# A change to a kernel

A Trainium2 kernel in Tile. Each change is traced through the code before it is run; then its result is given, and at the end why.

## The inputs

From the reference program:

~~~python
D_MODEL = 1024
BATCH = 1
SEQ = 256
DEPTH = 2
D_MIX = D_MODEL
S5_WIDTH = D_MIX // 2
S5_GROUP_CH = 16
S5_GROUPS = S5_WIDTH // S5_GROUP_CH
S5_STATE = 64
S5_CHUNK = 128
GLA_WIDTH = D_MIX - S5_WIDTH
GLA_HEADS = 4
GLA_DK = GLA_WIDTH // 2
GLA_HEAD_K = GLA_DK // GLA_HEADS
GLA_HEAD_V = GLA_WIDTH // GLA_HEADS
GLA_GATE_RANK = 16
GLA_GATE_TAU = 16.0
GLA_CHUNK = 64
IN_SPLITS = (S5_WIDTH, S5_WIDTH + GLA_DK, S5_WIDTH + 2 * GLA_DK, S5_WIDTH + 2 * GLA_DK + GLA_WIDTH, S5_WIDTH + 2 * GLA_DK + 2 * GLA_WIDTH)
IN_COLS = S5_WIDTH + 2 * GLA_DK + 2 * GLA_WIDTH + GLA_GATE_RANK
D_FF = 7 * D_MODEL // 2
N_EXPERTS = 8
TOP_K = 2
N_DENSE = (DEPTH + 1) // 2
N_MOE = DEPTH // 2
DN_ALPHA = (2.0 * DEPTH) ** 0.25
DN_BETA = (8.0 * DEPTH) ** -0.25
N_MOD = 6
MOD_STD = 0.1
LN_EPS = 1e-5
RMS_EPS = 1e-6
kernel_name = 'hymba_s5_gla_deepnorm_moe_trunk'
~~~

The reference program's inputs, by name, type and shape:

~~~text
x: float32 [1, 256, 1024]
c: float32 [1, 1024]
mod_w: float32 [2, 1024, 6144]
mod_b: float32 [2, 6144]
w_in: float32 [2, 1024, 2064]
w_out: float32 [2, 1024, 1024]
s5_lam_re: float32 [2, 32, 64]
s5_lam_im: float32 [2, 32, 64]
s5_log_dt: float32 [2, 32]
s5_b_re: float32 [2, 32, 64, 16]
s5_b_im: float32 [2, 32, 64, 16]
s5_c_re: float32 [2, 32, 16, 64]
s5_c_im: float32 [2, 32, 16, 64]
s5_d: float32 [2, 512]
s5_w_glu: float32 [2, 512, 512]
s5_b_glu: float32 [2, 512]
gla_w_alpha_up: float32 [2, 16, 256]
gla_b_alpha: float32 [2, 256]
gla_head_gain: float32 [2, 512]
ln_mix_g: float32 [2, 1024]
ln_mix_b: float32 [2, 1024]
ffn_w_gate: float32 [1, 1024, 3584]
ffn_w_up: float32 [1, 1024, 3584]
ffn_w_down: float32 [1, 3584, 1024]
moe_w_router: float32 [1, 1024, 8]
moe_b_router: float32 [1, 8]
moe_w_gate: float32 [1, 8, 1024, 3584]
moe_w_up: float32 [1, 8, 1024, 3584]
moe_w_down: float32 [1, 8, 3584, 1024]
ln_ffn_g: float32 [2, 1024]
ln_ffn_b: float32 [2, 1024]
~~~

## The kernel

This version passes the check below. Parts that the changes do not touch are left out, as marked.

~~~python
import math
from contextlib import ExitStack
import numpy as np
import concourse.bass as bass
import concourse.tile as tile
from concourse import mybir
from concourse._compat import with_exitstack
F32 = mybir.dt.float32
F32R = mybir.dt.float32r
I32 = mybir.dt.int32
AF = mybir.ActivationFunctionType
ALU = mybir.AluOpType
AX = mybir.AxisListType
PSUM = bass.MemoryType.PSUM
P = 128
T = 256
D = 1024
DFF = 3584
NE = 8
ALPHA = 4.0 ** 0.25
LN_EPS = 1e-5
RMS_EPS = 1e-6
LVL = (16, 8, 4, 2, 1, 0)
MAGIC = 1.5 * 2.0 ** 23
# ... lines 25 to 49 left out
    def __getitem__(self, i):
        if not isinstance(i, tuple):
            return list.__getitem__(self, i)
        s = i[1]
        o = s.start // 1024
        return list.__getitem__(self, o)[:, s.start - 1024 * o:s.stop - 1024 * o]
class Trunk:
    def __init__(self, ctx, tc, a):
        self.tc, self.nc, self.a = tc, tc.nc, a
        nc = tc.nc
        self.cst = ctx.enter_context(tc.tile_pool(name="cst", bufs=1))
        self.ring = ctx.enter_context(tc.tile_pool(name="ring", bufs=3))
        self.rings = [self.ring] * 3
        self.nraw = 0
        self.psum = ctx.enter_context(tc.tile_pool(name="psum", bufs=2, space=PSUM))
        self.dbg = a.get("dbg", {})
        cc = self.cst.tile([P, 848], F32, name="cc")
# ... lines 67 to 74 left out
        self.ones = self.cst.tile([P, P], F32, name="ones")
# ... lines 76 to 78 left out
    def bank(self, role):
        return self.psum.tile([P, 512], F32, name="bk" + role, tag="bk" + role)
    def mark(self, label):
        if "marks" in self.a:
            self.a["marks"].append((label, self.nc.get_next_instruction_name()))
    def debug(self, name, ap):
        if name in self.dbg:
            self.nc.sync.dma_start(self.dbg[name], ap)
    def slot(self):
        pool = self.rings[self.nraw % len(self.rings)]
        self.nraw += 1
        return pool.tile([P, 2048], F32, name="raw", tag="raw")
    def raw(self, src):
        t = self.slot()
        self.nc.sync.dma_start(t.rearrange("p (a b) -> p a b", a=src.shape[1]), src)
        return t
    def colunit(self, w, kh, c0, n=512):
        return w[512 * kh:512 * kh + 512, c0:c0 + n].rearrange("(k p) c -> p k c", p=P)
    def rowunit(self, w, r0):
        return w[r0:r0 + 256, :].rearrange("(k p) c -> p k c", p=P)
    def split(self, src, hi, lo):
        nc = self.nc
        nc.scalar.activation(hi, src, AF.Copy)
        nc.vector.tensor_tensor(lo, src, hi.bitcast(F32), op=ALU.subtract)
    def hilo(self, src):
        r = self.raw(src)
        wh, wl = Halves(), Halves()
        for h in range(2):
            wh.append(self.hlp.tile([P, 1024], F32R, name="wh", tag="wh", bufs=4))
            wl.append(self.hlp.tile([P, 1024], F32R, name="wl", tag="wl", bufs=4))
            self.split(r[:, 1024 * h:1024 * h + 1024], wh[h], wl[h])
        return wh, wl
    def load_cols(self, l):
        nc, a = self.nc, self.a
        q = nc.scalar if l == 0 else nc.gpsimd
        rows = self.tp.tile([P, P], F32, name=f"rows{l}", tag="rows")
        col = self.cst.tile([P, 98], F32, name=f"col{l}")
# ... lines 116 to 127 left out
    def init_mod(self):
        nc = self.nc
        cr = self.tp.tile([8, P], F32, name="c_rows")
# ... lines 131 to 134 left out
        ca = self.cst.tile([P, 8], F32, name="c_act")
        nc.scalar.activation(ca, ps[:, 0:8], AF.Silu)
        cz = self.cst.tile([P, 8, 32], F32, name="c_pad")
# ... lines 138 to 140 left out
        self.modc = {l: self.cst.tile([P, 4, 8], F32, name=f"modc{l}") for l in (0, 1)}
        yield
    def mod_units(self, l, which):
        return [self.raw(self.colunit(self.a["mod_w"][l], n % 2, 512 * (2 * which + n // 2))) for n in range(4)]
    def mod_pe(self, l, chunk, row, units):
        nc = self.nc
        ps = self.bank("m")
        for kh in range(2):
            u = units.pop(0) if units else self.raw(self.colunit(self.a["mod_w"][l], kh, 512 * chunk))
            for q in range(4):
                nc.tensor.matmul(ps[32 * q:32 * q + 32, :], self.c_pad[:, 4 * kh + q, :], u[:, 512 * q:512 * q + 512],
                                 start=(kh == 0), stop=(kh == 1), skip_group_check=True, tile_position=(0, 32 * q))
        nc.scalar.activation(row, ps, AF.Copy)
    def mod_dve(self, l, chunk, row, kh):
        nc = self.nc
        u = self.raw(self.colunit(self.a["mod_w"][l], kh, 512 * chunk))
        for q in range(4):
            k = 4 * kh + q
            src = u[:, 512 * q:512 * q + 512]
            if k == 0:
                nc.vector.tensor_scalar(row, src, self.c_act[:, 0:1], None, op0=ALU.mult)
            else:
                nc.vector.scalar_tensor_tensor(row, src, self.c_act[:, k:k + 1], row, op0=ALU.mult, op1=ALU.add)
    def mod(self, l, which, on_pe, units=None):
# ... lines 165 to 167 left out
        if gate:
            g = self.gtp.tile([P, D], F32, name=f"gt{l}{which}", tag="gt")
# ... lines 170 to 172 left out
        rows = [self.modp.tile([P, 512], F32, name="mrow", tag="mrow", bufs=2) for _ in range(2)]
# ... lines 174 to 200 left out
    def vexp(self, x, n, m1, tag):
        nc = self.nc
        V = lambda nm: self.tp.tile([P, n], F32, name=f"ve_{nm}{tag}")
# ... lines 204 to 213 left out
        e2 = self.tp.tile([P, n], I32, name=f"ve_e2{tag}")
# ... lines 215 to 224 left out
    def cmul(self, ore, oim, ar, ai, br, bi, t, eng=None):
        e = eng or self.nc.vector
        e.tensor_tensor(t[0], ar, br, op=ALU.mult)
        e.tensor_tensor(t[1], ai, bi, op=ALU.mult)
        e.tensor_tensor(t[2], ar, bi, op=ALU.mult)
        e.tensor_tensor(t[3], ai, br, op=ALU.mult)
        e.tensor_tensor(ore, t[0], t[1], op=ALU.subtract)
        e.tensor_tensor(oim, t[2], t[3], op=ALU.add)
    def s5_load(self, l):
# ... lines 234 to 236 left out
        rows = tp.tile([64, P], F32, name="s5rows")
# ... lines 238 to 241 left out
        ld = tp.tile([48, 2], F32, name="s5ld")
# ... lines 243 to 246 left out
        crow = tp.tile([P, 2, 4, 64], F32, name="s5crow", tag="s5crow")
# ... lines 248 to 250 left out
    def s5_tables(self, l):
        nc, a, tp = self.nc, self.a, self.tp
        V = nc.vector
# ... lines 254 to 259 left out
        par = tp.tile([P, 4, 16], F32, name="s5par")
# ... lines 261 to 265 left out
        bm = tp.tile([P, 2, 16, 16], F32, name="s5bm", tag="s5bm")
        nc.scalar.activation(bm, pb.rearrange("p (h a j) -> p a j h", h=16, a=2), AF.Copy)
        yield
        cm = tp.tile([P, 2, 16, 16], F32, name="s5cm")
# ... lines 270 to 275 left out
        N16 = lambda nm: tp.tile([P, 16], F32, name="s5_" + nm)
# ... lines 277 to 294 left out
        un = tp.tile([P, 2, 16], F32, name="s5un")
        pw = tp.tile([P, 2, 4, 16], F32, name="s5pw")
# ... lines 297 to 317 left out
        s4 = tp.tile([P, 4, 2, 16], F32, name="s5s4")
# ... lines 319 to 323 left out
        sc = [tp.tile([P, 16, 16], F32, name=f"s5sc{k}") for k in range(4)]
        bb = tp.tile([P, 2, 16, 16], F32, name="s5bb")
# ... lines 326 to 328 left out
        cp = self.tab.tile([P, 2, 16, 4, 32], F32, name="s5cp")
        c0 = tp.tile([P, 2, 16, 32], F32, name="s5c0", tag="s5bm")
        G = nc.gpsimd
        bps = [tp.tile([P, 8, 4, 32], F32, name=f"s5bp{n}") for n in range(2)]
# ... lines 333 to 336 left out
        gc = [tp.tile([P, 16, 16], F32, name=f"s5gc{k}") for k in range(4)]
# ... lines 338 to 341 left out
        nci = tp.tile([P, 16, 16], F32, name="s5nci")
# ... lines 343 to 354 left out
        bst = self.tab.tile([P, 16, 2, P], F32, name="s5bst")
        tri = self.tab.tile([P, 16, 4, 32], F32, name="s5tri")
# ... lines 357 to 391 left out
        e2, e4 = [tp.tile([P, 2, 16], F32, name=f"s5e{n}") for n in (2, 4)]
# ... lines 393 to 397 left out
        rot = self.tab.tile([P, 2, 16, 64], F32, name="s5rot")
# ... lines 399 to 401 left out
        e_4 = self.tab.tile([P, 16], F32, name="s5dec")
# ... lines 403 to 407 left out
        while n < 64:
# ... lines 409 to 418 left out
            if n < 64:
                nx = tp.tile([P, 2, 16], F32, name=f"s5st{n}")
# ... lines 421 to 431 left out
        dg = tp.tile([P, 16, 32], F32, name="s5dg", tag="s5crow")
# ... lines 433 to 438 left out
    def s5_state(self, l, uS):
        nc, wk, V = self.nc, self.wk, self.nc.vector
        t = self.s5
        xr = wk.tile([P, 16, 64], F32, name="s5xr")
        xi = wk.tile([P, 16, 64], F32, name="s5xi")
# ... lines 444 to 447 left out
        for g in range(4):
# ... lines 449 to 455 left out
            sn_ = wk.tile([P, 512], F32, name="s5sn", tag=("glkq", "s5sn")[g // 2], bufs=2)
# ... lines 457 to 460 left out
        for g in range(4):
# ... lines 462 to 471 left out
            tab, tde = [wk.tile([P, 2, 4, 64], F32, name="s5" + n, tag="s5" + n, bufs=1) for n in ("tab", "tde")]
# ... lines 473 to 480 left out
            dq = wk.tile([P, 4, 64], F32, name="s5dq", tag="s5dq", bufs=1)
# ... lines 482 to 484 left out
            vv = wk.tile([P, 2, 4, 64], F32, name="s5vv", tag="s5vv", bufs=1)
# ... lines 486 to 495 left out
    def s5_out(self, l, uS, xr, xi):
# ... lines 497 to 499 left out
        yg = wk.tile([P, 4, T], F32, name="s5yg")
# ... lines 501 to 513 left out
        for i2 in range(2):
            yn = wk.tile([P, 4, 4, 32], F32, name="s5yn", tag="s5tab", bufs=1)
# ... lines 516 to 533 left out
        for i in range(4):
            sg = wk.tile([P, T], F32, name="s5sg", tag=("s5tde", "s5vv")[i % 2], bufs=1)
            nc.scalar.activation(sg, pz[i // 2][:, 256 * (i % 2):256 * (i % 2) + 256], AF.Sigmoid,
                                 bias=self.cols["b_glu", l][:, i:i + 1])
            V.tensor_tensor(sg, yg[:, i, :], sg, op=ALU.mult)
            self.split(sg, self.hh[:, i, :], self.hl[:, i, :])
    def gla_run(self, l, q8, kT, aT, vn, gps):
        self.mark(f"gla{l}")
        nc, wk, V = self.nc, self.wk, self.nc.vector
        wa = wk.tile([16, 256], F32, name="wa")
# ... lines 544 to 548 left out
        S = lambda nm, tag=None, bufs=None: wk.tile([P, 512], F32, name=nm, tag=tag or nm, **({"bufs": bufs} if bufs else {}))
# ... lines 550 to 568 left out
        el = wk.tile([P, 8], F32, name="glel")
# ... lines 570 to 590 left out
        def block32(pb, n, kk, qq):
            for bk in range(8):
                tt, b4 = bk // 4, bk % 4
                for h in range(4):
                    pr, pa = h // 2, h % 2
                    r = slice(64 * pa, 64 * pa + 64)
                    o = 128 * (n % 3) + 64 * pr + 32 * tt
                    nc.tensor.matmul(pb[pa][32 * b4:32 * b4 + 32, o:o + 32], kk[r, pr, 32 * bk:32 * bk + 32],
                                     qq[r, pr, 32 * bk:32 * bk + 32], start=True, stop=True,
                                     tile_position=(64 * pa, 32 * b4))
        rds = []
        for g in range(2):
# ... lines 603 to 615 left out
            for n in range(3 * g, 3 * g + 3):
                kk, qq = level(LVL[n])
                block32(pb, n, kk, qq)
                if n == 5:
                    A = [wk.tile([P, 4, P], F32, name=f"glA{tt}", tag="s5sn", bufs=2) for tt in range(2)]
# ... lines 621 to 623 left out
                if n == 3 * g + 2:
                    for pa in range(2):
                        tm = wk.tile([P, 3, 4, 32], F32, name="gltm", bufs=1)
                        V.tensor_tensor(tm, pb[pa][:, 0:384].rearrange("p (l x i) -> p l x i", l=3, x=4),
                                        self.lmask[:, 3 * g:3 * g + 3, None, :].to_broadcast([P, 3, 4, 32]), op=ALU.mult)
                        rd = wk.tile([P, 2, 2, 32], F32, name=f"glrd{pa}{g}")
# ... lines 630 to 655 left out
        kn = wk.tile([P, 2, 256], F32, name="glkn", tag="s5xi")
        nc.scalar.activation(kn, pk.rearrange("p (t k) -> p t k", t=2), AF.Copy)
        st = wk.tile([P, 3, 2, P], F32, name="glst", tag="s5xr")
# ... lines 659 to 681 left out
        for tt in range(2):
# ... lines 683 to 701 left out
            ms = wk.tile([P, 4], F32, name="glms", tag="glms")
# ... lines 703 to 711 left out
        for tt in range(2):
# ... lines 713 to 715 left out
            xs = slice(128 * tt, 128 * tt + 128)
            self.split(pt.rearrange("p (k t) -> p k t", k=4), self.hh[:, 4:8, xs], self.hl[:, 4:8, xs])
        yield
    def rsqrt(self, x, n, tag):
        nc, V = self.nc, self.nc.vector
        y = self.sm.tile([P, n], F32, name=f"rq_y{tag}", tag=f"rq_y{tag}")
        t = self.sm.tile([P, n], F32, name=f"rq_t{tag}", tag=f"rq_t{tag}")
        V.tensor_scalar(y.bitcast(I32), x.bitcast(I32), -0.5, float(0x5f3759df), op0=ALU.mult, op1=ALU.add)
        for _ in range(3):
            V.tensor_tensor(t, y, y, op=ALU.mult)
            V.scalar_tensor_tensor(t, t, -0.5, x, op0=ALU.mult, op1=ALU.mult)
            V.scalar_tensor_tensor(y, t, 1.5, y, op0=ALU.add, op1=ALU.mult)
        return y
    def mixer(self, l, fill=()):
# ... lines 730 to 750 left out
        uS = wk.tile([P, 16, 64], F32, name="uS")
        uv = uS.rearrange("p (i q) c -> p i q c", q=4)
        def ustack(c, ps):
            if c % 2 == 0:
                return
            both = ubank[c // 2].rearrange("p (c t) -> p c t", c=2)
            for s in range(4):
                for q in range(4):
                    r = slice(32 * (3 - s), 32 * (3 - s) + 32)
                    dst, src = uv[r, c - 1:c + 1, q, :], both[32 * q:32 * q + 32, :, s::4]
                    if c == 1:
                        nc.scalar.activation(dst, src, AF.Copy)
                    else:
                        V.tensor_copy(dst, src)
        q8 = wk.tile([P, 2, T], F32, name="q8")
        kT = wk.tile([P, 2, T], F32, name="kT")
# ... lines 767 to 780 left out
        def qk(c, ps):
            if c < 2:
                nc.scalar.activation(q8[:, c, :], ps, AF.Copy, scale=0.125)
            else:
                nc.scalar.activation(kT[:, c - 2, :], ps, AF.Copy)
        wa = wk.tile([P, 8, 16], F32, name="wlow")
        nc.sync.dma_start(wa, w[:, 2048:2064].rearrange("(k p) c -> p k c", p=P))
        wah, wal = [wk.tile([P, 128], F32R, name=f"wlow{n}") for n in "hl"]
        self.split(wa.rearrange("p k c -> p (k c)"), wah, wal)
        stat(None, 512, 0, ustack)
        self.mark(f"win{l}q")
# ... lines 792 to 794 left out
        aT = wk.tile([16, T], F32, name="aT")
        vn = wk.tile([P, 2, 512], F32, name="vn")
        gps = wk.tile([P, 2, 512], F32, name="gn")
# ... lines 798 to 837 left out
    def norm_rows(self, l, gname, bname):
        g = self.lnp.tile([P, D], F32, name="lng", tag="lng")
        b = self.lnp.tile([P, D], F32, name="lnb", tag="lnb")
        self.nc.sync.dma_start(g, self.a[gname][l:l + 1, :].to_broadcast([P, D]))
        self.nc.sync.dma_start(b, self.a[bname][l:l + 1, :].to_broadcast([P, D]))
        return g, b
    def norm(self, l, ys, which, gb, mod=None, emit=None, hT=None):
# ... lines 845 to 848 left out
        if mod is not None:
# ... lines 850 to 852 left out
            cg = self.sm.tile([P, 8], F32, name="lncg", tag="lncg")
            cb = self.sm.tile([P, 8], F32, name="lncb", tag="lncb")
# ... lines 855 to 857 left out
        ts = ys if mod is None else [self.lnp.tile([P, D], F32, name=f"lnt{tt}") for tt in range(2)]
        mv = self.sm.tile([P, 2, 2], F32, name="lnmv", tag="lnmv")
        ve = self.sm.tile([P, 2], F32, name="lnve", tag="lnve")
        nb = self.sm.tile([P, 2], F32, name="lnnb", tag="lnnb")
        for tt in range(2):
            x, t = self.x[:, tt, :], ts[tt]
            st = self.sm.tile([P, 2, 6], F32, name="lnst", tag="lnst")
# ... lines 865 to 897 left out
    def h_block(self, ts, cg, cb, hT):
        nc, V = self.nc, self.nc.vector
        for k2 in range(4):
# ... lines 901 to 905 left out
            if hT is None:
                o = self.lnp.tile([P, 2, T], F32, name="htmp", tag="htmp", bufs=self.nht)
# ... lines 908 to 916 left out
            if hT is None:
                s = slice(2 * k2, 2 * k2 + 2)
                self.split(o, self.hh[:, s, :], self.hl[:, s, :])
    def ffn(self, i, extra):
        self.mark("ffn")
# ... lines 922 to 925 left out
        def hilo(src):
            r = self.hilo(src)
            next(extra, None)
            return r
# ... lines 930 to 943 left out
        def down(t, hf, mh, ml):
            wh, wl = hilo(self.rowunit(wd, 512 * t + 256 * hf))
            for f2 in range(2):
                for tt in range(2):
                    xs = slice(128 * tt, 128 * tt + 128)
                    for n, (mm, ww) in enumerate(((mh, wh), (mh, wl), (ml, wh))):
                        for h in range(2):
                            s = slice(1024 * f2 + 512 * h, 1024 * f2 + 512 * h + 512)
                            nc.tensor.matmul(ys[tt][h], mm[hf][:, f2, xs], ww[:, s],
                                             start=(t == 0 and hf == 0 and f2 == 0 and n == 0),
                                             stop=(t == 6 and hf == 1 and f2 == 1 and n == 2))
        prev = None
        for t in range(8):
            if t < 7:
                g = proj(wg, t)
                sg = self.fp.tile([P, 4, T], F32, name="sg", tag="sg", bufs=1)
# ... lines 960 to 967 left out
            if t < 7:
                mh, ml = [[self.fp.tile([P, 2, T], F32R, name=f"m{n}{hf}", tag=f"m{n}{hf}", bufs=1) for hf in range(2)] for n in "hl"]
# ... lines 970 to 972 left out
                for hf in range(2):
                    self.split(sg[:, 2 * hf:2 * hf + 2, :], mh[hf], ml[hf])
                prev = (mh, ml)
        for _ in extra:
            pass
        return ys
    def route(self, i):
# ... lines 980 to 982 left out
        wr = mp.tile([P, 8, NE], F32, name="wr")
        nc.gpsimd.dma_start(wr, a["moe_w_router"][i].rearrange("(k p) e -> p k e", p=P))
        br = mp.tile([P, NE], F32, name="br")
        nc.gpsimd.dma_start(br, a["moe_b_router"][i:i + 1, :].to_broadcast([P, NE]))
        B3 = [P, 2, NE]
        t3 = lambda nm: mp.tile(B3, F32, name="rt_" + nm)
        s1 = lambda nm: mp.tile([P, 2], F32, name="rt_" + nm)
        wp = mp.tile([P, 8, 32], F32, name="wrp")
        nc.gpsimd.memset(wp, 0.0)
        nc.gpsimd.tensor_copy(wp[:, :, 0:NE], wr)
        pt = self.bank("m")
        for k in range(8):
            q = k % 4
            nc.tensor.matmul(pt[32 * q:32 * q + 32, 0:T], wp[:, k, :], self.hT[:, k, :], start=(k < 4), stop=(k >= 4),
                             skip_group_check=True, tile_position=(0, 32 * q))
        lt = mp.tile([P, T], F32, name="rt_lt")
        nc.scalar.activation(lt, pt[:, 0:T], AF.Copy)
        lg = t3("lg")
        ps = self.bank("m")
        for tt in range(2):
            nc.tensor.matmul(ps[:, 8 * tt:8 * tt + 8], lt[:, 128 * tt:128 * tt + 128], self.sel8, start=(tt == 0), stop=True,
                             skip_group_check=True)
        V.tensor_tensor(lg, ps[:, 0:16].rearrange("p (t e) -> p t e", t=2), br[:, None, :].to_broadcast(B3), op=ALU.add)
        bc = lambda x: x[:, :, None].to_broadcast(B3)
        rev = self.rev8[:, None, :].to_broadcast(B3)
        def first_max(v, tag):
            m, sel, pk, oh = s1("m" + tag), t3("s" + tag), s1("p" + tag), t3("o" + tag)
            V.tensor_reduce(m, v, axis=AX.X, op=ALU.max)
            V.tensor_tensor(sel, v, bc(m), op=ALU.is_equal)
            V.tensor_tensor(sel, sel, rev, op=ALU.mult)
            V.tensor_reduce(pk, sel, axis=AX.X, op=ALU.max)
            V.tensor_tensor(oh, rev, bc(pk), op=ALU.is_equal)
            return m, oh
        m1, o1 = first_max(lg, "1")
        l2 = t3("l2")
        V.tensor_scalar(l2, o1, -1.0, 1.0, op0=ALU.mult, op1=ALU.add)
        V.tensor_tensor(l2, l2, lg, op=ALU.mult)
        V.scalar_tensor_tensor(l2, o1, -3.0e38, l2, op0=ALU.mult, op1=ALU.add)
        m2, o2 = first_max(l2, "2")
        w1, w2 = s1("w1"), s1("w2")
        V.tensor_tensor(w2, m2, m1, op=ALU.subtract)
        nc.scalar.activation(w2, w2, AF.Exp)
        V.tensor_scalar(w1, w2, 1.0, None, op0=ALU.add)
        V.reciprocal(w1, w1)
        V.tensor_tensor(w2, w2, w1, op=ALU.mult)
        wc, mk = t3("wc"), t3("mk")
        V.tensor_tensor(mk, o1, o2, op=ALU.add)
        V.tensor_tensor(o1, o1, bc(w1), op=ALU.mult)
        V.tensor_tensor(o2, o2, bc(w2), op=ALU.mult)
        V.tensor_tensor(wc, o1, o2, op=ALU.add)
        pr = self.bank("m")
        nc.tensor.matmul(pr[:, 0:8], self.tri, mk[:, 0, :], start=True, stop=False, skip_group_check=True)
        nc.tensor.matmul(pr[:, 8:16], self.tri, mk[:, 1, :], start=False, stop=False, skip_group_check=True)
        nc.tensor.matmul(pr[:, 8:16], self.ones, mk[:, 0, :], start=False, stop=False, skip_group_check=True)
        nc.tensor.matmul(pr[:, 16:24], self.ones, mk[:, 0, :], start=False, stop=False, skip_group_check=True)
        nc.tensor.matmul(pr[:, 16:24], self.ones, mk[:, 1, :], start=False, stop=True, skip_group_check=True)
        pos = t3("pos")
        V.scalar_tensor_tensor(pos, pr[:, 0:16].rearrange("p (t e) -> p t e", t=2), 1.0, mk, op0=ALU.add, op1=ALU.mult)
        V.tensor_scalar(pos, pos, -1.0, None, op0=ALU.add)
        mx = mp.tile([P, 1], F32, name="rt_mx")
        V.tensor_reduce(mx, pr[:, 16:24], axis=AX.X, op=ALU.max)
        over = mp.tile([P, 1], I32, name="rt_over")
        V.tensor_scalar(over, mx, 128.0, None, op0=ALU.is_gt)
        return pos, wc, over
    def onehot(self, pos, oh, first):
        V = self.nc.vector
        for tt in range(2):
            if first:
                V.tensor_scalar(oh[:, tt, :], self.iota, float(first), pos[:, tt, :], op0=ALU.add, op1=ALU.is_equal)
            else:
                V.tensor_scalar(oh[:, tt, :], self.iota, pos[:, tt, :], None, op0=ALU.is_equal)
    def slots(self, oh, wc):
        nc = self.nc
        ps = self.bank("m")
        for tt in range(2):
            nc.tensor.transpose(ps[:, 128 * tt:128 * tt + 128], oh[:, tt, :], self.ident)
        for tt in range(2):
            nc.tensor.matmul(ps[:, 256:257], oh[:, tt, :], wc[:, tt, :], start=(tt == 0), stop=(tt == 1), skip_group_check=True)
        return ps
    def moe_weights(self, i):
        a = self.a
        def sources():
            prev = None
            for e in range(NE):
                for t in range(7):
                    for w in (a["moe_w_gate"][i, e], a["moe_w_up"][i, e]):
                        for kh in range(2):
                            yield self.colunit(w, kh, 512 * t)
                    if prev is not None:
                        yield from down(*prev)
                    prev = (e, t)
            yield from down(*prev)
        def down(e, t):
            for hf in range(2):
                yield self.rowunit(a["moe_w_down"][i, e], 512 * t + 256 * hf)
        def parts():
            for src in sources():
                r = self.raw(src)
                for h in range(2):
                    wh = self.hlp.tile([P, 1024], F32R, name="wh", tag="wh", bufs=4)
                    wl = self.hlp.tile([P, 1024], F32R, name="wl", tag="wl", bufs=4)
                    self.split(r[:, 1024 * h:1024 * h + 1024], wh, wl)
                    yield wh, wl
        self.wgen, self.wq = parts(), []
    def moe_ahead(self, n=1):
        for _ in range(n):
            self.wq += [w for w in [next(self.wgen, None)] if w]
    def moe(self, l, i, routed):
        self.mark("moe")
        nc, V, a, mp = self.nc, self.nc.vector, self.a, self.mp
        sh, sc = self.modc[l][:, 2, :], self.modc[l][:, 3, :]
        pos, wc, over = routed
        acc = [mp.tile([P, D], F32, name=f"acc{tt}") for tt in range(2)]
        gt = self.gt[l, 5]
        mst = ExitStack()
        mw = mst.enter_context(self.tc.tile_pool(name="mw", bufs=1, side="right"))
        xhs = self.hlp.tile([P, 8, T], F32R, name="xh", tag="xh2", bufs=1)
        xls = self.hlp.tile([P, 8, T], F32R, name="xl", tag="xl2", bufs=1)
        side = []
        def step():
            if side and next(side[0], side) is side:
                side.pop(0)
                step()
        def part(mm):
            mm(*self.wq.pop(0))
            self.moe_ahead()
            step()
        G = {}
        def gather(e):
            oh = mw.tile([P, 2, 2, P], F32R, name="oh")
            for j in range(2):
                self.onehot(pos[:, :, e + j:e + j + 1], oh[:, :, j, :], 0)
            for _ in range(3):
                yield
            for j in range(2):
                ps = self.slots(oh[:, :, j, :].bitcast(F32), wc[:, :, e + j:e + j + 1])
                oT = mw.tile([P, T], F32R, name="oT", tag="oT", bufs=4)
                ws = mw.tile([P, 1], F32, name="ws", tag="ws", bufs=4)
                G[e + j] = [x[:, :, 128 * j:128 * j + 128] for x in (xhs, xls)] + [oT, ws]
                yield
                nc.scalar.activation(oT, ps[:, 0:256], AF.Copy)
                nc.scalar.activation(ws, ps[:, 256:257], AF.Copy)
            xg = mw.tile([P, 8, 2, P], F32, name="xg")
            G["xg"] = xg
            for k2 in range(4):
                pg = self.bank("m")
                for kk in range(2):
                    k = 2 * k2 + kk
                    for n, xx in enumerate(self.xs):
                        for tt in range(2):
                            nc.tensor.matmul(pg[:, 256 * kk:256 * kk + 256], xx[:, tt, 128 * k:128 * k + 128],
                                             oh[:, tt].rearrange("p j s -> p (j s)"),
                                             start=(kk == 0 and n == 0 and tt == 0), stop=(n == 1 and tt == 1), skip_group_check=True)
                yield
                for kk in range(2):
                    k = 2 * k2 + kk
                    o, d = pg[:, 256 * kk:256 * kk + 256], xg[:, k].rearrange("p j s -> p (j s)")
                    if k2 % 2:
                        V.tensor_scalar(d, o, sc[:, k:k + 1], sh[:, k:k + 1], op0=ALU.mult, op1=ALU.add)
                    else:
                        nc.scalar.activation(d, o, AF.Identity, bias=sh[:, k:k + 1], scale=sc[:, k:k + 1])
                yield
            xsplit(e)
        def xsplit(e):
            self.split(G["xg"][:, :, e % 2, :], *G[e][0:2])
        def proj(xh, xl):
            ps = self.bank("g")
            for k2 in range(4):
                def mm(wh, wl):
                    for k in range(2):
                        s = slice(512 * k, 512 * k + 512)
                        for n, (xx, ww) in enumerate(((xh, wh), (xh, wl), (xl, wh))):
                            nc.tensor.matmul(ps, xx[:, 2 * k2 + k, :], ww[:, s], start=(k2 == 0 and k == 0 and n == 0),
                                             stop=(k2 == 3 and k == 1 and n == 2))
                yield mm
            yield ps
        def turn(m, mhl):
            pt = self.bank("m")
            for f in range(4):
                nc.tensor.transpose(pt[:, 128 * f:128 * f + 128], m[:, 128 * f:128 * f + 128], self.ident)
            yield
            self.split(pt, *mhl)
            yield
        def down(t, mhl, y):
            mh, ml = mhl
            for f in range(4):
                def mm(wh, wl):
                    for n, (mm, ww) in enumerate(((mh, wh), (mh, wl), (ml, wh))):
                        for h in range(2):
                            nc.tensor.matmul(y[h], mm[:, 128 * f:128 * f + 128], ww[:, 512 * h:512 * h + 512],
                                             start=(t == 0 and f == 0 and n == 0), stop=(t == 6 and f == 3 and n == 2))
                part(mm)
        def scatter(e, y):
            _, _, oT, ws = G[e]
            yp = self.gtp.tile([P, D], F32, name="yp", tag="gt")
            yh, yl = [[mw.tile([P, 512], F32R, name=nm, tag=nm) for _ in range(2)] for nm in ("yh", "yl")]
            for h in range(2):
                s = slice(512 * h, 512 * h + 512)
                V.scalar_tensor_tensor(yp[:, s], y[h], ws, gt[:, s], op0=ALU.mult, op1=ALU.mult)
                yield
            for h in range(2):
                s = slice(512 * h, 512 * h + 512)
                self.split(yp[:, s], yh[h], yl[h])
                for tt in range(2):
                    yield
                    ps = self.bank("m")
                    nc.tensor.matmul(ps, oT[:, 128 * tt:128 * tt + 128], yh[h], start=True, stop=False)
                    nc.tensor.matmul(ps, oT[:, 128 * tt:128 * tt + 128], yl[h], start=False, stop=True)
                    yield
                    o = acc[tt][:, s]
                    if e == 0:
                        V.scalar_tensor_tensor(o, self.x[:, tt, s], ALPHA, ps, op0=ALU.mult, op1=ALU.add)
                    else:
                        V.tensor_tensor(o, o, ps, op=ALU.add)
        def both(xh, xl):
            r = []
            for _ in range(2):
                for v in proj(xh, xl):
                    if callable(v):
                        part(v)
                r.append(v)
                yield v
        with self.tc.manual_schedule(engines={nc.vector.engine, nc.tensor.engine}):
            for _ in gather(0):
                pass
            xsplit(1)
            prev = None
            for e in range(NE):
                for t in range(7):
                    if t == 0 and e and e % 2 == 0:
                        xsplit(e + 1)
                    xh, xl, _, _ = G[e]
                    gu = both(xh, xl)
                    g = next(gu)
                    m = self.modp.tile([P, 512], F32, name="m", tag="mrow", bufs=2)
                    nc.scalar.activation(m, g, AF.Silu)
                    u = next(gu)
                    V.tensor_tensor(m, m, u, op=ALU.mult)
                    mhl = [mw.tile([P, 512], F32R, name=f"m{n}", tag=f"m{n}", bufs=2) for n in "hl"]
                    if prev is not None:
                        down(*prev)
                        if t == 0:
                            side.append(scatter(e - 1, prev[2]))
                    side.insert(0, turn(m, mhl))
                    if t == 0:
                        y = [self.bank("ws"[e % 2]) for _ in range(2)]
                    if t == 3 and e % 2 and e + 1 < NE:
                        side.append(gather(e + 1))
                    prev = (t, mhl, y)
            while side:
                step()
            down(*prev)
            for _ in scatter(NE - 1, y):
                pass
        mst.close()
        self.moe_overflow(l, i, pos, wc, over, acc)
        return acc
    def moe_overflow(self, l, i, pos, wc, over, acc):
        self.mark("ovf")
        nc, V, a, tc = self.nc, self.nc.vector, self.a, self.tc
        sh, sc = self.modc[l][:, 2, :], self.modc[l][:, 3, :]
        gt = self.gt[l, 5]
        from concourse.bass import ds
        wg = a["moe_w_gate"][i].rearrange("e a b -> (e a) b")
        wu = a["moe_w_up"][i].rearrange("e a b -> (e a) b")
        wd = a["moe_w_down"][i].rearrange("e a b -> (e a) b")
        ov = nc.values_load(over[0:1, 0:1], min_val=0, max_val=1)
        with tc.If(ov > 0):
            with tc.tile_pool(name="ovf", bufs=1, side="right") as op:
                cp, cw = op.tile([P, 2, NE], F32, name="ocp"), op.tile([P, 2, NE], F32, name="ocw")
                V.tensor_copy(cp, pos)
                V.tensor_copy(cw, wc)
                with tc.For_i(0, NE, 1) as ei:
                    oh = op.tile([P, 2, P], F32, name="ooh")
                    self.onehot(cp[:, :, 0:1], oh, 128)
                    ps = self.slots(oh, cw[:, :, 0:1])
                    oT = op.tile([P, T], F32, name="ooT")
                    ws = op.tile([P, 1], F32, name="ows")
                    V.tensor_copy(oT, ps[:, 0:256])
                    V.tensor_copy(ws, ps[:, 256:257])
                    xg = op.tile([P, 8, P], F32, name="oxg")
                    for k4 in range(2):
                        pg = self.bank("m")
                        for kk in range(4):
                            k = 4 * k4 + kk
                            for tt in range(2):
                                nc.tensor.matmul(pg[:, 128 * kk:128 * kk + 128], self.x[:, tt, 128 * k:128 * k + 128], oh[:, tt, :],
                                                 start=(kk == 0 and tt == 0), stop=(tt == 1), skip_group_check=True)
                        for kk in range(4):
                            k = 4 * k4 + kk
                            V.tensor_scalar(xg[:, k, :], pg[:, 128 * kk:128 * kk + 128], sc[:, k:k + 1], sh[:, k:k + 1],
                                            op0=ALU.mult, op1=ALU.add)
                    y = [self.bank("w") for _ in range(2)]
                    for t in range(7):
                        gu = []
                        for w in (wg, wu):
                            p = self.bank("g")
                            for kh in range(2):
                                r = op.tile([P, 2048], F32, name="oraw", tag="oraw", bufs=2)
                                nc.sync.dma_start(r.rearrange("p (k c) -> p k c", k=4),
                                                  w[ds(ei * D + 512 * kh, 512), 512 * t:512 * t + 512].rearrange("(k p) c -> p k c", p=P))
                                for k4 in range(4):
                                    k = 4 * kh + k4
                                    nc.tensor.matmul(p, xg[:, k, :], r[:, 512 * k4:512 * k4 + 512], start=(k == 0), stop=(k == 7))
                            gu.append(p)
                        m = op.tile([P, 512], F32, name="om", tag="om")
                        nc.scalar.activation(m, gu[0], AF.Silu)
                        V.tensor_tensor(m, m, gu[1], op=ALU.mult)
                        pt = self.bank("m")
                        for f in range(4):
                            nc.tensor.transpose(pt[:, 128 * f:128 * f + 128], m[:, 128 * f:128 * f + 128], self.ident)
                        mT = op.tile([P, 512], F32, name="omT")
                        V.tensor_copy(mT, pt)
                        for hf in range(2):
                            r = op.tile([P, 2048], F32, name="oraw", tag="oraw", bufs=2)
                            nc.sync.dma_start(r.rearrange("p (k c) -> p k c", k=2),
                                              wd[ds(ei * DFF + 512 * t + 256 * hf, 256), :].rearrange("(k p) c -> p k c", p=P))
                            for f2 in range(2):
                                f = 2 * hf + f2
                                for h in range(2):
                                    nc.tensor.matmul(y[h], mT[:, 128 * f:128 * f + 128],
                                                     r[:, 1024 * f2 + 512 * h:1024 * f2 + 512 * h + 512],
                                                     start=(t == 0 and f == 0), stop=(t == 6 and f == 3))
                    for h in range(2):
                        yw = op.tile([P, 512], F32, name="oyw", tag="om")
                        V.scalar_tensor_tensor(yw, y[h], ws, gt[:, 512 * h:512 * h + 512], op0=ALU.mult, op1=ALU.mult)
                        for tt in range(2):
                            ps = self.bank("m")
                            nc.tensor.matmul(ps, oT[:, 128 * tt:128 * tt + 128], yw, start=True, stop=True)
                            o = acc[tt][:, 512 * h:512 * h + 512]
                            V.tensor_tensor(o, o, ps, op=ALU.add)
                    for cur in (cp, cw):
                        for e in range(NE - 1):
                            V.tensor_copy(cur[:, :, e:e + 1], cur[:, :, e + 1:e + 2])
@with_exitstack
def trunk(ctx: ExitStack, tc: tile.TileContext, a, out):
    nc = tc.nc
    K = Trunk(ctx, tc, a)
    def pool(st, name, bufs=1, side="right"):
        return st.enter_context(tc.tile_pool(name=name, bufs=bufs, side=side, reuse_waits="tile"))
    K.gtp = pool(ctx, "gtp", 2, "left")
    K.modp = pool(ctx, "modp", 2, "left")
    K.sm = pool(ctx, "sm", 2, "left")
    K.x = K.cst.tile([P, 2, D], F32, name="x")
    run = lambda *gens: [None for g in gens for _ in g]
    lay = ExitStack()
    K.hlp = pool(ctx, "hlp", 2, "left")
    def h_tiles():
        K.hh = K.hlp.tile([P, 8, T], F32R, name="hh", tag="xh2", bufs=1)
        K.hl = K.hlp.tile([P, 8, T], F32R, name="hl", tag="xl2", bufs=1)
    K.tab = pool(lay, "tab0")
    K.wka = pool(lay, "wka0")
    with ExitStack() as st:
        K.tp = pool(st, "tp0")
        ringa = pool(st, "ringa", 2)
        K.rings = [K.ring] * 3 + [ringa] * 2
        K.lnp, K.nht = K.tp, 1
        im, lc = K.init_mod(), K.load_cols(0)
        next(im)
        K.s5_load(0)
        u0 = K.mod_units(0, 0)
        next(lc)
        nc.scalar.dma_start(K.x, a["x"][0].rearrange("(t p) d -> p t d", p=P))
        run(im)
        ta = K.s5_tables(0)
        for _ in range(2):
            next(ta)
        m0 = K.mod(0, 0, True, u0)
        next(m0), next(m0)
        run(lc, m0, K.mod(0, 1, True))
        h_tiles()
        K.mark("h0")
        for v in ta:
            if v == "late":
                break
        K.h_block([K.x[:, tt, :] for tt in range(2)], K.modc[0][:, 1, :], K.modc[0][:, 0, :], None)
        mix = K.mixer(0, [K.mod(0, w, True) for w in (2, 3, 4)])
        next(mix)
        K.mark("s5tabb0")
        run(ta)
        K.rings = [K.ring] * 3
        K.nht = 2
    for l in range(2):
        if l:
            K.wka = pool(lay, "wka1")
            mix = K.mixer(1, [K.mod(1, 5, True)])
            next(mix)
        K.wk = pool(lay, f"wk{l}")
        run(mix)
        lay.close()
        nxt = ExitStack()
        if l == 0:
            K.tab = pool(nxt, "tab1")
            st = ExitStack()
            ringb = pool(st, "ringb", 2)
            K.rings = [K.ring] * 3 + [ringb] * 2
        else:
            st = ExitStack()
            K.mp = pool(st, "mp")
        ys = K.w_out(l)
        if l:
            ringb = pool(st, "ringc", 7)
            K.rings = [K.ring] * 3 + [ringb] * 7
            K.moe_weights(0)
            K.moe_ahead(2)
        with ExitStack() as st2:
            K.lnp = pool(st2, f"lnp{l}")
            h_tiles()
            K.hT = None if l == 0 else K.lnp.tile([P, 8, T], F32, name="hT")
            K.norm(l, ys, 2, K.norm_rows(l, "ln_mix_g", "ln_mix_b"), mod=(l, 2), hT=K.hT)
            if l:
                K.xs = [K.mp.tile([P, 2, D], F32R, name=f"x{n}") for n in "hl"]
                for tt in range(2):
                    K.split(K.x[:, tt, :], K.xs[0][:, tt, :], K.xs[1][:, tt, :])
                K.moe_ahead(2)
                routed = K.route(0)
# ... lines 1399 to 1406 left out
            def extras():
                lc = K.load_cols(1)
                next(lc)
                yield from K.mod(0, 5, True)
                yield from lc
                ta = K.s5_tables(1)
                for w in (0, 1, 2, 3, 4):
                    for _ in K.mod(1, w, w == 2):
                        yield
                        if next(ta, 0) is None:
                            yield
                yield from ta
# ... lines 1419 to 1438 left out
_INS = ['x', 'c', 'mod_w', 'mod_b', 'w_in', 'w_out', 's5_lam_re', 's5_lam_im', 's5_log_dt', 's5_b_re', 's5_b_im',
# ... lines 1440 to 1442 left out
def kernel(**inputs):
# ... lines 1444 to 1450 left out
    for name in _INS + ['cst']:
        arr = shape_constants() if name == 'cst' else _np.ascontiguousarray(inputs[name])
        arrays[f"in_{name}_dram"] = arr
        args[name] = nc.dram_tensor(f"in_{name}_dram", arr.shape, _mybir.dt.from_np(arr.dtype), kind="ExternalInput").ap()
    out = nc.dram_tensor("out_0_dram", (1, T, D), _mybir.dt.float32, kind="ExternalOutput").ap()
# ... lines 1456 to 1460 left out
~~~

## The check

Each version is built for the chip and then run in the instruction-level simulator with its race detector on. The run must end, and the outputs must be finite and agree with the reference within bounds. A version can fail by a data race, a semaphore race, a deadlock, NaN or inf, wrong values, a read of memory that it has not written, or a refusal by the build. The simulator fills memory that was never written with NaN and refuses most reads of bytes that still belong to an earlier tile. Tile gives a tile its slot at its first write; tiles of one tag take their slots in the order in which the code first writes them, while other ready work may be reordered; a deadlock over slots is found when the kernel is built.

## Change 1, to the kernel above

~~~diff
--- before.py
+++ after.py
@@ -1183,6 +1183,8 @@
             for h in range(2):
                 s = slice(512 * h, 512 * h + 512)
                 self.split(yp[:, s], yh[h], yl[h])
+                yield
+                yield
                 for tt in range(2):
                     yield
                     ps = self.bank("m")
~~~

### Trace

1. The diff has one hunk, in `scatter`, inside `for h in range(2)`. Two bare `yield` lines go in after `self.split(yp[:, s], yh[h], yl[h])`. No instruction, tile, shape, index or start flag changes. Only the emission position of what follows moves: the `bkm` matmuls, the `acc` adds and the h=1 split, all relative to the weight splits, projections, `down` matmuls and `turn`.

2. How many steps does each `t` supply? `both` makes 2 x 4 `part` calls and `down` makes 4, each ending in `step()`, so 12. The front `turn` uses two. On its third call `next(side[0], side) is side` holds, it is popped, and the inner `step()` advances the next generator. That leaves 10 steps per `t` for the background work.

3. Scatter resumptions by hand, after the change:
   - 1, 2: `yp` halves, reading `y[0]`, `y[1]`.
   - 3: split h0. 4 and 5: idle.
   - 6: matmuls tt0. 7: add. 8: matmuls tt1.
   - 9: add, then split h1. 10 and 11: idle.
   - 12: matmuls tt0. 13: add. 14: matmuls tt1. 15: add and end.
   
   There were 10 yields and are now 14, so the end moves from resumption 11 to 15.

4. Where does that fall? `side.append(scatter(e - 1, prev[2]))` runs at t=0 after `down`, then `turn` goes in front. At t=1 resumptions 1 to 6 run in the projections and 7 to 10 in `down`. At t=2 two steps go to the t=1 `turn`, then 11 to 15 run. Scatter ends inside the projections of t=2, before `if t == 3 and e % 2 and e + 1 < NE` appends a gather.

5. Can gather now finish too late? It is appended after `down` at t=3 and has 3 + 2 + 8 = 13 yields. Ten resumptions run in t=4 and the remaining four in t=5. `xsplit(e)` is emitted before the next expert's `G[e]` is read, and the start point is the same as before the change.

6. Are the expert accumulators at risk? Expert e+1 takes `self.bank("ws"[e % 2])` with the same tag as e-1. The reads of `y[h]` are in resumptions 1 and 2, ahead of both new yields, at t=1 of expert e. The reuse is an expert later. Both reads precede it in emission and Tile orders the slot reuse.

7. Does tag `bkm`, with two slots, deadlock? Scatter holds one bank between its matmuls and the add (6-7, 8-9, 12-13, 14-15). A t boundary falls after resumption 10, where scatter holds no bank. The inserted `turn` takes one bank, and its `self.split(pt, *mhl)` is emitted before scatter resumes. At most one other live bank exists, and every reader is emitted before the allocation that needs its slot.

8. `yh` and `yl` have one slot per tag in pool `mw` (bufs=1), with two tiles each. Does the h=1 split overwrite h=0 data? The first write of `yh[1]` is at resumption 9, after the tt1 matmuls of h=0 at 8. Tile makes that write wait for the release. Those matmuls need only `oT`, `yh[0]`, `yl[0]` and a bank whose reader is earlier, so no cycle closes. The next scatter starts an expert later, after this one ended.

9. `manual_schedule` fixes vector and tensor order. Do the weight splits placed between the scatter split and its matmuls block? `part` emits `mm` first and `moe_ahead` second. The queue holds four pairs (2 + 2 ahead) against `bufs=4`, so a new `wh`/`wl` waits on the matmul just emitted. That edge points backward in emission, whatever scatter has done. The scalar engine may reorder ready work, but its scatter split depends on `yp` and the slot release only, both earlier.

10. `yp` uses tag `gt` with bufs=2. It now lives to resumption 9 rather than 7; the next `yp` is an expert later and `gt[l, 5]` keeps the other slot. `oT` and `ws` have four slots: scatter of e-1 ends at t=2, gather starts writing new ones at t=4 or later, so their last reads still come first.

11. Are `acc` updates still ordered? Each scatter ends before the next begins, so the `e == 0` write comes before the first `tensor_tensor(o, o, ps)` on each region, on one engine with Tile's dependencies. The final `for _ in scatter(NE - 1, y)` exhausts the generator, and extra yields emit nothing there. Scatter 6 ends at e=7, t=2. `while side: step()` drains only the last `turn`; a popped last generator calls `step()` with `side` empty, which returns.

12. Left-out lines (`split` is printed; `mixer`, `norm` and others are not) do not touch this path. Arithmetic and summation order are unchanged. The riskiest new placement is the later h=1 work across the t=1/t=2 boundary with a `turn` in front. It is closed by the idle state at resumption 10, with no bank held, and by completion before t=3. The forecast is a pass.

Verdict before the run: it passes the check (chance of passing: 96 in 100).

### Result

The version passed the check.

## Why change 1 passed

A near version deadlocked:

~~~text
DeadlockException: Deadlock detected!
Tile raw_8624 (needed by I-8625, InstDMACopy from kernel.py::93) is waiting for a slot of tag 'raw' (without tag= or offset=, a tile's tag is its name) of pool 'ring' (bufs=3); all of that tag's slots are held by raw_8363, raw_8389, raw_8416.
Tile yh_8288 (needed by I-8330, InstActivation from kernel.py::101) is waiting for a slot of tag 'yh' (without tag= or offset=, a tile's tag is its name) of pool 'mw' (bufs=1); all of that tag's slots are held by yh_8287.
[cut]
~~~

From that version to this one:

~~~diff
--- before.py
+++ after.py
@@ -1182,9 +1182,8 @@
                 yield
             for h in range(2):
-                self.split(yp[:, 512 * h:512 * h + 512], yh[h], yl[h])
+                s = slice(512 * h, 512 * h + 512)
+                self.split(yp[:, s], yh[h], yl[h])
                 yield
-            yield
-            for h in range(2):
-                s = slice(512 * h, 512 * h + 512)
+                yield
                 for tt in range(2):
                     yield
~~~

Pool `mw` has `bufs=1`, and `yh, yl` make two tiles each under one tag, so `yh[0]` and `yh[1]` share one slot, as do `yl[0]` and `yl[1]`. The rule, from the stated Tile behaviour, is that a tile takes its slot at its first write. So `yh[1]` can be written only after the last read of `yh[0]`, which is the tt=1 matmul pair.

In this version `self.split(yp[:, s], yh[h], yl[h])` stands inside the same `for h in range(2)` as those matmuls. The h=0 matmuls are emitted before the h=1 split, and the wait points backward. The two added `yield` lines only place more work between a split and its matmuls.

The near version ran both splits in a loop of their own, ahead of any matmul. Its message shows `yh_8288` waiting for tag `yh` of `mw` (bufs=1), held by `yh_8287`: the h=1 split waits for h=0 matmuls written later. The needing instruction is an `InstActivation`, the first half of `split`. Likely the vector half and the later weight splits then stalled behind it in the `manual_schedule` order. The message does show `raw_8624` waiting on `ring`, whose three slots are held; the part that would close the cycle is cut.

On a chip. No chip run of this version is shown, and a pass in the simulator leaves that open.

The trace in hindsight. The forecast was right. Step 8 decided it: one slot per tag, first write of `yh[1]` at resumption 9, last h=0 matmuls at 8. The recount agrees: 14 yields against 10, end at resumption 15 against 11, 10 background steps per `t`, 13 yields in `gather`. Step 9's four queued weight pairs and step 10's claim that `gt[l, 5]` keeps the other slot rest partly on left-out lines of `trunk` and `mod`; the pass shows no slot deadlock there. It also settles the doubts of steps 7 and 8 about `bkm` and `yh`.

To carry over. When a change moves or spaces steps under `manual_schedule` in a generator that makes several tiles of one tag with one slot (here `yh` and `yl` in the `bufs=1` pool), check that each tile's last read is still emitted before the next tile's first write.
